# A change to a kernel

A Trainium2 kernel in raw Bass. Each change is traced through the code before it is run; then its result is given, and at the end why.

## The inputs

From the reference program:

~~~python
D_MODEL = 1024
BATCH = 1
SEQ = 256
DEPTH = 1
CONV_DIM = 512
CONV_WIDTH = 3
NSA_HEADS = 8
NSA_KV_GROUPS = 2
NSA_HPG = NSA_HEADS // NSA_KV_GROUPS
NSA_HEAD_DIM = 64
NSA_DIM = NSA_HEADS * NSA_HEAD_DIM
CMP_LEN = 32
CMP_STRIDE = 16
CMP_HIDDEN = 256
SLC_LEN = 64
SLC_TOPN = 8
SLC_FORCE_BONUS = 1e6
WINDOW = 512
NSA_QBLOCK = 64
GDN_HEADS = 4
GDN_HEAD_DIM = 128
GDN_DIM = GDN_HEADS * GDN_HEAD_DIM
GDN_CONV = 4
GDN_CHUNK = 64
N_BRANCH = 3
BRANCH_DIM = 512
IN_SPLITS = (3 * CONV_DIM, NSA_DIM, 6 * NSA_KV_GROUPS * NSA_HEAD_DIM, 3 * NSA_HEADS, 3 * GDN_DIM, GDN_DIM, GDN_HEADS, GDN_HEADS)
D_IN = 3 * CONV_DIM + NSA_DIM + 6 * NSA_KV_GROUPS * NSA_HEAD_DIM + 3 * NSA_HEADS + 4 * GDN_DIM + 2 * GDN_HEADS
MOE_GROUPS = 4
EXPERTS_PER_GROUP = 8
N_EXPERTS = MOE_GROUPS * EXPERTS_PER_GROUP
TOPK_IN_GROUP = 2
EXPERT_FF = 512
MOE_BLOCK = 256
RMS_EPS = 1e-6
NEG_INF = -1e30
DEPTH_2 = 4
N_MIXERS = 4
N_A = (DEPTH_2 + 3) // 4
N_B = (DEPTH_2 + 2) // 4
N_D = DEPTH_2 // 4
def setup_inputs(seed=0):
    out = dict(first_inputs(seed))
    for name, value in second_inputs(seed + 1).items():
        if name != "x":
            out[name + "_2"] = value
    return out
def setup_inputs(seed=0):
    import zlib
    import numpy as np
    out = dict(_drawn_inputs(seed))
    spreads = {}
    factors = {'nsa_qk_gain': 5.988,
     'cmp_pe': 8.0,
     'gdn_out_gain': 4.898,
     'b_gate': 8.0,
     'b_router_group': 5.395,
     'b_router_expert': 4.738,
     'ada_b_2': 5.105,
     'mlstm_norm_2': 8.0,
     'swa_sinks_2': 8.0,
     'hgrn_lower_bounds_2': 6.007,
     'hgrn_norm_2': 8.0,
     'diff_norm_2': 8.0}
    for name, (base, spread) in spreads.items():
        noise = np.random.default_rng([zlib.crc32(name.encode()), seed]).standard_normal(out[name].shape)
        drawn = base * np.exp(spread * noise) if base else spread * noise
        out[name] = __import__('jax').numpy.asarray(drawn.astype(out[name].dtype))
    for name, factor in factors.items():
        out[name] = (out[name] * factor).astype(out[name].dtype)
    return out
~~~

## The kernel

This version passes the check below. Parts that the changes do not touch are left out, as marked.

~~~python
import itertools
import math
from contextlib import ExitStack
import numpy as np
import concourse.bass as bass
from concourse import mybir
F32 = mybir.dt.float32
F32R = mybir.dt.float32r
I32 = mybir.dt.int32
ALU = mybir.AluOpType
ACT = mybir.ActivationFunctionType
AX = mybir.AxisListType
P = 128
BANK = 512
# ... lines 15 to 20 left out
        self.eng, self.sem, self.n = eng, sem, 0
# ... lines 22 to 38 left out
    def sem(self, name):
        self.sems.append(self.nc.alloc_semaphore(f"{self.name}_{name}"))
        return self.sems[-1]
    def sb(self, name, shape, dt=F32):
        return self.ctx.enter_context(self.nc.sbuf_tensor(f"{self.name}_{name}", shape, dt))
# ... lines 44 to 47 left out
    k.nc, k.T, k.NT, k.stop = nc, T, T // P, None
    sb = lambda name, shape: ctx.enter_context(nc.sbuf_tensor(name, shape, F32))
    k.X = sb("X", [P, k.NT, 1024])
# ... lines 51 to 56 left out
    k.ps = ctx.enter_context(nc.psum_tensor("ps", [P, 8, BANK], F32))
# ... lines 58 to 112 left out
    after(pool.affine_select(out=half, in_=half, compare_op=ALU.is_ge, fill=0.0, base=0,
                             pattern=[[-2 * b, P // (2 * b)], [0, b]], channel_multiplier=1))
    after(pool.affine_select(out=half, in_=half, compare_op=ALU.is_ge, fill=0.0, base=b - 1,
                             pattern=[[2 * b, P // (2 * b)], [0, b]], channel_multiplier=-1))
# ... lines 117 to 127 left out
ALPHA = 8 ** 0.25
# ... lines 129 to 135 left out
class Stream:
    def __init__(self, nc, name, plan, unit, shared, raw_at, half_at):
# ... lines 138 to 140 left out
        for part, pieces in plan:
# ... lines 142 to 145 left out
        part = lambda region, at: [i if i is None else region[:, i * unit:(i + 1) * unit] for i in at]
        self.raw, self.hi, self.lo = (part(r, at) for r, at in zip(shared, (raw_at, half_at, half_at)))
        self.landed = [nc.alloc_semaphore(f"{name}_landed{i}") for i in range(slots)]
        self.high, self.split = nc.alloc_semaphore(name + "_high"), nc.alloc_semaphore(name + "_split")
        self.used = nc.alloc_semaphore(name + "_used")
# ... lines 151 to 195 left out
    def lower(self, dve, end):
        while self.lowered < min(end, len(self.pieces)):
# ... lines 198 to 202 left out
            dve.tensor_tensor(p.at(self.lo[m % self.held]), p.at(self.raw[n % self.slots]),
                              p.at(self.hi[m % self.held]).bitcast(F32), ALU.subtract).then_inc(self.split, 1)
# ... lines 205 to 221 left out
def product(pe, out, a_hi, a_lo, b_hi, b_lo, start, stop):
    pe.matmul(out, a_hi, b_hi, start=start, stop=False, skip_group_check=True)
    pe.matmul(out, a_hi, b_lo, start=False, stop=False, skip_group_check=True)
    return pe.matmul(out, a_lo, b_hi, start=False, stop=stop, skip_group_check=True)
# ... lines 226 to 228 left out
    for part in (slice(0, P // 2), slice(P // 2, P)):
        last = pe.matmul(out[part], a[:, part], b, start=start, stop=stop, skip_group_check=True)
# ... lines 231 to 244 left out
    def __init__(self, k, st, parts, x, narrow=(), parted=False):
        self.parted = parted
        self.k, self.S, self.x, self.chunks, self.marks, self.narrow = k, k.stream, x, [], {}, narrow
# ... lines 248 to 268 left out
        S = self.S
# ... lines 270 to 309 left out
        S = self.S
# ... lines 311 to 319 left out
        S = self.S
# ... lines 321 to 328 left out
FT, HID = 2, 2816
N_BLOCKS = HID // (FT * P)
# ... lines 331 to 346 left out
def project(k, name, finish, feature_major=False, also=(), beside=None, between=None, stirs=0, opening=None, taken=None):
    nc, T, ps, S = k.nc, k.T, k.ps, k.stream
# ... lines 349 to 351 left out
    with Stage(nc, name) as st:
# ... lines 353 to 355 left out
        extra = beside(st, drained, also_landed) if beside else {}
# ... lines 357 to 444 left out
ALPHA = 8 ** 0.25
ROPE_THETA = 500000.0
def column_loads(k, A, layer, site):
    c = k.cols
    bias = A["ada_b_2"][layer, site]
# ... lines 450 to 468 left out
def first_hidden(k, name):
    nc, T, NT, ps, S = k.nc, k.T, k.NT, k.ps, k.stream
    with Stage(nc, name) as st:
# ... lines 472 to 499 left out
        def _(act):
            for i in range(8):
                act.activation(full[:, i, :], ps[:, 4 + i // 2, i % 2 * T:(i % 2 + 1) * T], ACT.Identity,
                               scale=k.cols[:, 0, 2, i:i + 1], bias=k.cols[:, 0, 3, i:i + 1]).then_inc(scaled, 1)
# ... lines 504 to 519 left out
    X = k.X[:].rearrange("p t (c n) -> p (t c) n", c=2)
# ... lines 521 to 523 left out
class PastNorm:
    def __init__(self, k, st, A, layer, room=None):
# ... lines 526 to 531 left out
    def scale(self, dve, t):
# ... lines 533 to 542 left out
    S = k.stream
# ... lines 544 to 551 left out
    S = k.stream
# ... lines 553 to 563 left out
    S = k.stream
# ... lines 565 to 571 left out
class EarlyOut:
    SUMS = {(0, 0): 0, (1, 0): 1, (0, 1): 2, (1, 1): 7}
    def __init__(self, k, st, y, woven, layer, turn_banks, free=None):
        self.k, self.S, self.y, self.woven, self.turn_banks = k, k.stream, y, woven, turn_banks
# ... lines 576 to 593 left out
    def pe_products(self, pe, marks):
        k, S = self.k, self.S
        for n, mark in enumerate(marks):
# ... lines 597 to 609 left out
            for kt in (2 * q, 2 * q + 1):
                last = product(pe, k.ps[:, self.sums[t, c], :], k.h_hi[:, kt, at], k.h_lo[:, kt, at], x[0][:, kt, :],
# ... lines 612 to 621 left out
    def dve_splits(self, dve, marks):
        for q in range(2):
# ... lines 624 to 626 left out
            dve.tensor_tensor(self.k.h_lo[:, at, :].rearrange("p k t -> p (k t)"), self.k.ps[:, self.turn_banks[q], :],
                              self.k.h_hi[:, at, :].rearrange("p k t -> p (k t)").bitcast(F32), ALU.subtract
# ... lines 629 to 635 left out
def layer_tail(k, A, layer, y, out):
    nc, T, NT, ps, X, S = k.nc, k.T, k.NT, k.ps, k.X, k.stream
    h_hi, h_lo = k.h_hi, k.h_lo
    o = S.range[f"out{layer}"][0]
    f0, f_end = S.range[f"ffn{layer}"]
    order = block_order()
    final, early, woven = layer == 3, layer != 2, layer % 2
    sum_of = lambda site, t, c: EarlyOut.SUMS[t, c] if woven and not site else 4 + 2 * t + c
    N_ADA = 0 if final else 48
    gate = [k.gates[:, (2 * layer + s) % 3, :] for s in range(2)]
    with Stage(nc, f"t{layer}") as st:
        lnr = st.sb("lnr", [P, 4 if final else 2, 1024])
        silu, hidden = st.sb("silu", [P, NT, FT * P]), st.sb("hidden", [P, NT, FT * P])
        hid_hi, hid_lo = (st.sb(n, [P, 2, FT, T], F32R) for n in ("hid_hi", "hid_lo"))
        full = st.sb("full", [P, 4, T])
# ... lines 651 to 657 stand in the diff
        row_banks, row_summed, row_kept = (5, 6) if woven else (1, 3), st.sem("row_summed"), st.sem("row_kept")
        if final:
            kept, stored, centred = st.sem("kept"), st.sem("stored"), st.sem("centred")
# ... lines 661 to 671 left out
        def _(sp):
            S.send(sp, f0 + 2)
            lines = [A["ln_g_2"][layer, 0], A["ln_b_2"][layer, 0]]
            if final:
# ... lines 676 to 679 left out
            if not final:
# ... lines 681 to 684 left out
            S.send(sp, S.reach(f_end, min(f_end + 2, len(S.pieces))))
            if final:
# ... lines 687 to 693 left out
        def _(pool):
# ... lines 695 to 699 left out
                pool.dma_start(aw[:, m % 4, :], ada_w[s][b * P:(b + 1) * P, third * 1024:(third + 1) * 1024]
                               ).then_inc(ada_landed[m % 4], 16)
            def root(n):
# ... lines 703 to 708 stand in the diff
            root(1)
            for m in range(4, N_ADA):
                fetch(m)
            if not final:
# ... lines 713 to 719 left out
        def _(pe):
            def turn_norm(site, t):
                for i in range(8):
# ... lines 723 to 729 stand in the diff
                        last.then_inc(turned2, 1)
            for q in range(2 * early, 4):
                for i in (2 * q, 2 * q + 1):
# ... lines 733 to 736 left out
            def out_part(t, c, w, a):
                at = slice(t * P, (t + 1) * P)
                for kt in range(a, a + 4):
                    last = product(pe, ps[:, sum_of(0, t, c), :], h_hi[:, kt, at], h_lo[:, kt, at],
                                   w[0][:, kt - a, :], w[1][:, kt - a, :], kt == 0, kt == 7)
                return last
            if early:
                out_part(1, 1, k.early, 0).then_inc(S.used, 1)
                for c in range(2):
                    w = S.take(pe)
                    pe.wait_ge(xs, 2)
                    out_part(0, c, w, 4).then_inc(part, 1)
                    out_part(1, c, w, 4).then_inc(S.used, 1)
            else:
# ... lines 751 to 756 left out
                out_part(0, 0, w, 4).then_inc(part, 1)
# ... lines 758 to 760 left out
                out_part(0, 1, v, 4).then_inc(part, 1)
                out_part(1, 1, w, 0).then_inc(S.used, 1)
                out_part(1, 1, v, 4).then_inc(S.used, 1)
            if layer:
                pe.wait_ge(k.bias_landed[1], 16 * layer)
                for c in range(2):
                    last = pe.matmul(ps[:, row_banks[c], :], k.ones[:], gate[1][:, c * BANK:(c + 1) * BANK], start=True, stop=True)
# ... lines 768 to 773 left out
            def gate_up(b, a):
# ... lines 775 to 777 left out
                for kt in range(a, a + 4):
                    if b == 0:
                        pe.wait_ge(hs, splits_for(max(kt, 1)))
                    for t in range(NT):
                        at = slice(t * P, (t + 1) * P)
                        last = product(pe, ps[:, b % 2 * 2 + t, :], h_hi[:, kt, at], h_lo[:, kt, at],
                                       w[0][:, kt - a, :], w[1][:, kt - a, :], kt == 0, kt == 7)
                last.then_inc(S.used, 1)
            def turn_hidden(b):
                pe.wait_ge(made, b + 1)
                for f in range(FT):
                    for t in range(NT):
# ... lines 790 to 802 stand in the diff
            def column_sums(s, bank):
                for i in range(16):
                    op = narrow(pe, ps[:, bank, i:i + 1], ada[:, s, i * P:(i + 1) * P], k.ones[:, 0:1], True, True)
# ... lines 806 to 812 left out
            for kind, b, a in order[:-2]:
# ... lines 814 to 817 left out
                else:
# ... lines 819 to 821 left out
                    for t in range(NT):
                        for c in range(2):
                            last = down(b, w, t, c)
                    last.then_inc(S.used, 1)
            sums = None
            pe.wait_ge(hid_split, N_BLOCKS - 1)
            w, v = S.take(pe), S.take(pe)
            down(N_BLOCKS - 2, w, 0, 0)
            turn_hidden(N_BLOCKS - 1)
            if not final:
# ... lines 832 to 836 left out
            down(N_BLOCKS - 1, v, 0, 0, sums).then_inc(part, 1)
            down(N_BLOCKS - 2, w, 0, 1, sums)
            down(N_BLOCKS - 1, v, 0, 1).then_inc(part, 1)
# ... lines 840 to 846 stand in the diff
                pe.wait_ge(ada_kept, 1)
                pe.wait_ge(merged, 1)
                turn_norm(1, 0)
# ... lines 850 to 856 left out
        def _(act):
            for q in range(2 * early, 4):
                act.wait_ge(turned, q + 1 - 2 * early)
# ... lines 860 to 862 left out
            def modulated(site):
                for i in range(8):
                    act.wait_ge(turned2, 4 * site + i // 2 + 1)
                    if i >= 4:
                        act.wait_ge(hs, len(SPLITS) * site + splits_for(i - 4))
# ... lines 868 to 873 stand in the diff
                               ).then_inc(ada_kept, 1)
            if layer:
                act.wait_ge(row_summed, 1)
                for c in range(2):
# ... lines 878 to 883 stand in the diff
                kind, b, a = order[n]
                if kind == "GU" and a == 0 and b >= 1:
                    act.wait_ge(hid_turned, b)
                    act.copy(hid_hi[:, (b - 1) % 2].rearrange("p f t -> p (f t)"), ps[:, (b - 1) % 2 * 2, :]
# ... lines 888 to 893 left out
            act.wait_ge(hid_turned, N_BLOCKS)
            act.copy(hid_hi[:, (N_BLOCKS - 1) % 2].rearrange("p f t -> p (f t)"), ps[:, (N_BLOCKS - 1) % 2 * 2, :]
                     ).then_inc(hid_high, 1)
# ... lines 897 to 902 stand in the diff
        @block.vector
        def _(dve):
            after = Chain(dve, step)
            for q in range(2 * early, 4):
                dve.wait_ge(xh, q + 1 - 2 * early)
                at = h_hi[:, 2 * q:2 * q + 2, :].rearrange("p k t -> p (k t)").bitcast(F32)
                dve.tensor_tensor(h_lo[:, 2 * q:2 * q + 2, :].rearrange("p k t -> p (k t)"), ps[:, q + 2 * woven, :], at,
                                  ALU.subtract).then_inc(xs, 1)
            S.lower(dve, o + (5 if early else 4))
            added = 0
            def add(site, t, c):
                nonlocal added
                added += 1
                cols = slice(c * BANK, (c + 1) * BANK)
                dve.tensor_tensor(y[:, t, cols], ps[:, sum_of(site, t, c), :], gate[site][:, cols], ALU.mult
                                  ).then_inc(gated, 1)
                dve.wait_ge(gated, added)
                after(dve.scalar_tensor_tensor(X[:, t, cols], X[:, t, cols], ALPHA, y[:, t, cols], ALU.mult, ALU.add))
# ... lines 921 to 933 stand in the diff
            def divide(site):
                for q, (a, z) in enumerate(SPLITS):
                    at, buf = slice(a, z), full[:, a % 4:a % 4 + z - a, :]
# ... lines 937 to 939 left out
                    dve.tensor_tensor(h_lo[:, at, :], buf, h_hi[:, at, :].bitcast(F32), ALU.subtract
                                      ).then_inc(hs, 1)
            dve.wait_ge(part, 1)
            add(0, 0, 0)
            dve.wait_ge(S.used, o + (3 if early else 2))
            add(0, 1, 0)
            S.lower(dve, f0 + 1)
# ... lines 947 to 960 stand in the diff
            def split_hidden(b):
                dve.wait_ge(hid_high, b + 1)
                dve.tensor_tensor(hid_lo[:, b % 2].rearrange("p f t -> p (f t)"), ps[:, b % 2 * 2, :],
                                  hid_hi[:, b % 2].rearrange("p f t -> p (f t)").bitcast(F32), ALU.subtract
                                  ).then_inc(hid_split, 1)
            for n, (kind, b, a) in enumerate(order):
                S.lower(dve, min(f0 + n + S.held, f_end))
# ... lines 968 to 993 left out
            split_hidden(N_BLOCKS - 1)
            S.lower(dve, f_end + 1)
            def centre_row(t):
                for c in range(2):
                    cols = slice(c * BANK, (c + 1) * BANK)
                    dve.scalar_tensor_tensor(X[:, t, cols], X[:, t, cols], mv[:, 1, t, 0:1], lnr[:, 2, cols],
                                             ALU.subtract, ALU.mult).then_inc(centred, 1)
            def finish_row(t):
                dve.wait_ge(rooted, NT + t + 1)
                for c in range(2):
                    cols = slice(c * BANK, (c + 1) * BANK)
                    dve.wait_ge(centred, 2 * t + c + 1)
                    dve.scalar_tensor_tensor(X[:, t, cols], X[:, t, cols], rs[:, 1, t:t + 1], lnr[:, 3, cols],
                                             ALU.mult, ALU.add).then_inc(kept, 1)
            dve.wait_ge(part, 3)
            add(1, 0, 0)
            dve.wait_ge(part, 4)
            add(1, 0, 1)
            moments(1, 0)
            if final:
                centre_row(0)
                finish_row(0)
            else:
                dve.wait_ge(cols_landed, 16 * len(pairs))
                dve.wait_ge(ada_cols, 1)
                after(add_sums(k, dve, 0, ps[:, 2, 0:16]))
# ... lines 1020 to 1031 stand in the diff
                dve.wait_ge(sums_read, 1)
                merge_columns(k, dve, after, 1)
                S.lower(dve, f_end + 2)
# ... lines 1035 to 1037 left out
class AdaptiveRows:
    def __init__(self, k, name, w, thirds, slots, blocks=range(8)):
# ... lines 1040 to 1042 left out
        self.landed = [nc.alloc_semaphore(f"{name}_landed{i}") for i in range(self.depth)]
        self.added = nc.alloc_semaphore(name + "_added")
# ... lines 1045 to 1059 left out
    def add(self, dve, count=1):
        for _ in range(count):
            n, b = self.done, self.done % self.depth
            kt, third = self.blocks[n // 3], n % 3
            row, at, c = self.slots[b], self.thirds[third], self.cond[:, kt:kt + 1]
            dve.wait_ge(self.landed[b], 16 * (n // self.depth + 1))
            if n >= 3:
                dve.wait_ge(self.added, n - 2)
            if kt == 0:
                op = dve.tensor_scalar(at, row, c, None, ALU.mult)
            else:
                op = dve.scalar_tensor_tensor(at, row, c, at, ALU.mult, ALU.add)
            op.then_inc(self.added, 1)
            self.done += 1
# ... lines 1074 to 1079 left out
        self.k, self.site, self.ada, self.loads = k, site, ada, column_loads(k, A, layer, site)[:-1]
# ... lines 1081 to 1094 left out
        after = Chain(dve, self.step)
# ... lines 1096 to 1105 left out
NG, NE = 4, 8
HB = 256
NP, SL = NG * NE // 2, 64
# ... lines 1109 to 1127 left out
def slot_gates(pe, M, out, perm, v):
    for x in range(4):
        part = slice(x % 2 * SL, (x % 2 + 1) * SL)
# ... lines 1131 to 1145 left out
def route(k, A, M):
    nc, T, NT, ps, S, X = k.nc, k.T, k.NT, k.ps, k.stream, k.X
    N, R = NG * NE, NG + 1
    with Stage(nc, "rt") as st:
        sb = st.sb
# ... lines 1151 to 1155 left out
        asg, both = sb("asg", [P, NT, NG, NE]), sb("both", [P, NT, NG, NE])
# ... lines 1157 to 1175 left out
        def _(pool):
# ... lines 1177 to 1180 left out
            for t in range(NT):
                pool.wait_ge(q["spread"], t + 1)
                pool.tensor_tensor(ss[:, t:t + 1], ss[:, t:t + 1], k.nhalf[:, 0:1], ALU.pow).then_inc(q["rooted"], 1)
# ... lines 1184 to 1218 left out
        def _(act):
# ... lines 1220 to 1226 left out
            for t in range(NT):
                act.wait_ge(q["rooted"], t + 1)
                act.activation(M.h_hi[:, t, :], X[:, t, :], ACT.Copy, scale=ss[:, t:t + 1]).then_inc(q["high"], 1)
            act.wait_ge(q["chosen"], 1)
            act.activation(ex[:], ex[:], ACT.Exp).then_inc(q["raised"], 1)
            for i in range(8):
                act.wait_ge(q["gathered"], i // 2 + 1)
                act.activation(M.hg[0][:, i, :], ps[:, i // 2, i % 2 * 256:(i % 2 + 1) * 256], ACT.Copy,
                               scale=k.wgain[:, i:i + 1])
# ... lines 1236 to 1240 left out
        def _(dve):
            after = Chain(dve, q["step"])
            for t in range(NT):
                dve.wait_ge(q["squared"], t + 1)
                dve.tensor_scalar(ss[:, t:t + 1], ss[:, t:t + 1], 1e-6, None, ALU.add).then_inc(q["spread"], 1)
# ... lines 1246 to 1248 left out
            for t in range(NT):
                dve.wait_ge(q["high"], t + 1)
                dve.scalar_tensor_tensor(M.h_lo[:, t, :], X[:, t, :], ss[:, t:t + 1], M.h_hi[:, t, :].bitcast(F32),
                                         ALU.mult, ALU.subtract).then_inc(q["low"], 1)
# ... lines 1253 to 1294 left out
            gate = M.gate[:].rearrange("p t (g e) -> p t g e", g=NG)
            dve.tensor_tensor(gate, both[:], asg[:], ALU.add).then_inc(q["weighted"], 1)
# ... lines 1297 to 1301 left out
def late_programs(k, A, M, st, kept_sums, flagged, silu_at, prod_at, hid_at):
    nc, NT, ps, S, X = k.nc, k.NT, k.ps, k.stream, k.X
    N, U, FT = NG * NE, 2, 2
# ... lines 1305 to 1424 left out
    def scalar_pass(act, found):
# ... lines 1426 to 1428 left out
        def expert(i, n, m):
            for u in range(U):
# ... lines 1431 to 1434 left out
                act.activation(silu[:, u, :], ps[:, 2 * u, :HB], ACT.Silu).then_inc(silued, 1)
        def program():
            act.wait_ge(rows_turned, 1)
            for i in range(8):
                last = act.activation(xT[:, i, :], ps[:, i // 2, i % 2 * 256:(i % 2 + 1) * 256], ACT.Copy,
                                      scale=k.wgain[:, i:i + 1])
# ... lines 1441 to 1468 left out
def experts(k, A, M):
    nc, NT, ps, S, X = k.nc, k.NT, k.ps, k.stream, k.X
    NF = 4
    y_hi, y_lo = k.last_hi, k.last_lo
    with Stage(nc, "ex") as st:
        silu, prod, hidT = st.sb("silu", [P, BANK]), st.sb("prod", [P, BANK]), st.sb("hidT", [P, NF, P])
        silued, made, turned, copied = (st.sem(n) for n in ("silued", "made", "turned", "copied"))
        raised, kept, spread, added = st.sem("raised"), st.sem("kept"), st.sem("spread"), st.sem("added")
# ... lines 1477 to 1495 left out
        def _(sp):
# ... lines 1497 to 1499 left out
            for n in range(2):
                slot = S.slots - 2 + n
                final = max(m for m in range(len(S.pieces)) if m % S.slots == slot)
                sp.wait_ge(S.used, final + 1)
                N2.send(sp, n + 1)
        @block.tensor
        def _(pe):
# ... lines 1507 to 1520 left out
            def down(p, u):
                w = [S.take(pe), S.take(pe)]
                if u == 0:
                    pe.wait_ge(copied, p + 1)
                    if p == NP - 1:
                        pe.wait_ge(added, 4 * (p - 1))
                    elif p:
                        pe.wait_ge(kept, 2 * p)
                for f in (2 * u, 2 * u + 1):
                    for c in range(2):
                        for h in range(2):
                            part = slice(h * SL, (h + 1) * SL)
                            last = pe.matmul(ps[part, sum_bank(p) + c, :], hidT[:, f, part],
                                             w[h][:, f - 2 * u, c * BANK:(c + 1) * BANK], start=f == 0, stop=f == NF - 1,
                                             skip_group_check=True)
                            if f % 2 == c == 1:
                                last.then_inc(S.used, 1)
            def scatter(p, t):
                if p or t:
                    pe.wait_ge(added, 4 * p + 2 * t)
                for c in range(2):
# ... lines 1542 to 1545 left out
                    pe.matmul(out, at, y_lo[:, cols], start=False, stop=True, skip_group_check=True).then_inc(spread, 1)
# ... lines 1547 to 1614 left out
        def _(act):
            def copy(p):
                act.wait_ge(turned, p + 1)
                if p:
                    act.wait_ge(S.used, ends["down", p - 1])
                act.copy(hidT[:].rearrange("p f s -> p (f s)"), ps[:, 2, :]).then_inc(copied, 1)
            def take(v, j):
# ... lines 1622 to 1626 left out
                else:
                    c = (0, 1, None, 2, 3)[j]
                    for i in (2 * c, 2 * c + 1):
                        last = act.activation(M.hg[v % 2][:, i, :], ps[:, 3, i % 2 * 256:(i % 2 + 1) * 256], ACT.Copy,
                                              scale=k.wgain[:, i:i + 1])
                    last.then_inc(taken, 1)
            def keep(p):
                act.wait_ge(S.used, ends["down", p])
                if p:
                    act.wait_ge(spread, 4 * p)
                act.copy(y_hi, ps[:, 4:6, :].rearrange("p c n -> p (c n)")).then_inc(raised, 1)
            for p in range(NP):
# ... lines 1639 to 1643 left out
                act.wait_ge(S.used, ends["gate", p])
# ... lines 1645 to 1654 left out
            act.activation(k.gates[:, 1, :], ps[:, 0:2, :].rearrange("p c n -> p (c n)"), ACT.Identity,
                           bias=k.ones[:, 0:1])
            found = first_of(act)
            act.wait_ge(S.used, ends["down", NP - 1])
            act.wait_ge(spread, 4 * (NP - 1))
# ... lines 1660 to 1663 left out
        def _(dve):
            def keep(p):
                dve.wait_ge(raised, p + 1)
                for c in range(2):
                    cols = slice(c * BANK, (c + 1) * BANK)
                    dve.tensor_tensor(y_lo[:, cols], ps[:, 4 + c, :], y_hi[:, cols].bitcast(F32),
                                      ALU.subtract).then_inc(kept, 1)
            def add(p, t):
                for c in range(2):
                    cols = slice(c * BANK, (c + 1) * BANK)
                    dve.wait_ge(spread, 4 * p + 2 * t + c + 1)
                    dve.tensor_tensor(X[:, t, cols], X[:, t, cols], ps[:, out_bank(p) + c, :], ALU.add
                                      ).then_inc(added, 1)
# ... lines 1677 to 1707 left out
def moe_block(k, A, site):
    nc, T, NT = k.nc, k.T, k.NT
    N = NG * NE
    with ExitStack() as own:
        sb = lambda name, shape, dt=F32: own.enter_context(nc.sbuf_tensor("moe_" + name, shape, dt))
        M = Kept()
        M.fac, M.flags, M.over, M.count = sb("fac", [P, NP]), sb("flags", [P, 2], I32), sb("over", [P, 1]), sb("count", [P, N])
        M.cum, M.gate, M.late_gate = (sb(n, [P, NT, N]) for n in ("cum", "gate", "late_gate"))
# ... lines 1716 to 1720 left out
        M.site = site
# ... lines 1722 to 1724 left out
def hybrid_plan(A):
    w = A["w_in"][0]
    gate, branch = A["w_gate"][0], A["w_branch"][0]
# ... lines 1728 to 1742 left out
def first_norm(k, A, gain, masks):
    nc, T, NT, ps, S, X = k.nc, k.T, k.NT, k.ps, k.stream, k.X
    with Stage(nc, "fb") as st:
# ... lines 1746 to 1748 left out
        small, squared, spread, rooted = st.sem("small"), st.sem("squared"), st.sem("spread"), st.sem("rooted")
        normed, turned, scaled, hh, hs = (st.sem(n) for n in ("normed", "turned", "scaled", "hh", "hs"))
# ... lines 1751 to 1761 left out
        def _(act):
# ... lines 1763 to 1769 left out
            for i in range(8):
# ... lines 1771 to 1773 left out
                act.activation(full[:, i % 4, :], ps[:, 4 + i // 2, i % 2 * T:(i % 2 + 1) * T], ACT.Copy,
                               scale=gain[:, i:i + 1]).then_inc(scaled, 1)
            S.lift(act, 3)
        @block.gpsimd
        def _(pool):
# ... lines 1779 to 1781 left out
            for t in range(NT):
                pool.wait_ge(spread, t + 1)
                pool.tensor_tensor(ss[:, t:t + 1], ss[:, t:t + 1], k.nhalf[:, 0:1], ALU.pow).then_inc(rooted, 1)
# ... lines 1785 to 1787 left out
        def _(dve):
            for t in range(NT):
                dve.wait_ge(squared, t + 1)
                dve.tensor_scalar(ss[:, t:t + 1], ss[:, t:t + 1], 1e-6, None, ALU.add).then_inc(spread, 1)
            for t in range(NT):
                dve.wait_ge(rooted, t + 1)
                dve.tensor_scalar(h[:, t, :], X[:, t, :], ss[:, t:t + 1], None, ALU.mult).then_inc(normed, 1)
            S.lower(dve, 1)
            for q in range(4):
# ... lines 1797 to 1800 left out
                dve.tensor_tensor(k.h_lo[:, at, :], buf, k.h_hi[:, at, :].bitcast(F32), ALU.subtract).then_inc(hs, 1)
            S.lower(dve, 3)
        @block.tensor
        def _(pe):
            for t in range(NT):
                pe.wait_ge(normed, t + 1)
# ... lines 1807 to 1813 left out
    S = g.S
    for n in range(S.sent, S.reach(g.end, g.end + S.held - 1)):
        before = n - S.slots
# ... lines 1817 to 1821 left out
class GateAndBranch:
    def __init__(self, k, st, parts, x, bias, sg, merged, whole=None, U=None):
        self.k, self.bias, self.sg, self.merged, self.whole, self.U = k, bias, sg, merged, whole, U
# ... lines 1825 to 1847 left out
    def dve_drain(self, dve, c):
# ... lines 1849 to 1855 left out
        r, half, cols = self.where(c)
        if name.startswith("ga"):
            dve.wait_ge(self.bias_landed, 16 * self.bias[r][1])
# ... lines 1859 to 1883 left out
    nc, T, NT, ps, S = k.nc, k.T, k.NT, k.ps, k.stream
# ... lines 1885 to 1888 left out
        sb = st.sb
# ... lines 1890 to 1901 left out
        Sm, wT = sb("S", [P, H, D]), sb("wT", [P, H, P])
# ... lines 1903 to 1926 left out
        bank = lambda i: ps[:, i, :].rearrange("p (h c) -> p h c", h=H)
# ... lines 1928 to 1950 left out
            pool.tensor_tensor(f, f, k.nhalf[:, 0:16], ALU.pow).then_inc(q["rooted"], 1)
# ... lines 1952 to 2294 left out
def sparse_attention(k, A, B, yn, ada):
    nc, T, NT, ps, S = k.nc, k.T, k.NT, k.ps, k.stream
# ... lines 2297 to 2299 left out
    with Stage(nc, "ns") as st:
        sb = st.sb
# ... lines 2302 to 2372 left out
            pool.tensor_tensor(nr[:], nr[:], k.nhalf[:, 0:24], ALU.pow).then_inc(q["rooted"], 1)
# ... lines 2374 to 2501 left out
        def chain_act(act):
# ... lines 2503 to 2513 left out
            for n in range(2):
                act.wait_ge(q["q_turned"], n + 1)
                act.activation(qT[:, 2 * n:2 * n + 2, :].rearrange("p k t -> p (k t)"), ps[:, 4 + n, :], ACT.Copy,
                               scale=D ** -0.5).then_inc(q["q_copied"], 1)
# ... lines 2518 to 2534 left out
            def raise_up(i):
                n, t, heads = units[i]
                act.wait_ge(q["biased"], i + 1)
                for j in range(2):
                    last = act.activation(sc[:, i % 3, j, :(t + 1) * P], sc[:, i % 3, j, :(t + 1) * P], ACT.Exp,
                                          bias=mx[:, i % 3, j:j + 1], accum_out=sm[:, i % 3, j:j + 1])
# ... lines 2541 to 2556 left out
        def chain_dve(dve):
# ... lines 2558 to 2657 left out
            def bias(i):
# ... lines 2659 to 2715 left out
def mix_out(k, A, B, yn, whole, ada):
    nc, T, NT, ps, S, X = k.nc, k.T, k.NT, k.ps, k.stream, k.X
    with Stage(nc, "mx") as st:
# ... lines 2719 to 2727 left out
        part, added = st.sem("part"), st.sem("added")
        mine, bias = k.gates[:, 0, :], A["ada_b_2"]
# ... lines 2730 to 2829 left out
        after = Chain(dve, step)
# ... lines 2831 to 2848 left out
def hybrid_block(k, A, masks, third, first_site):
    nc, NT, T = k.nc, k.NT, k.T
    B = Kept()
    B.router_landed = first_site.sem("router_landed")
    with ExitStack() as own:
        sb = lambda name, shape, dt=F32: own.enter_context(nc.sbuf_tensor("fb_" + name, shape, dt))
# ... lines 2855 to 2860 left out
        with ExitStack() as inner:
# ... lines 2862 to 2868 left out
            with nc.sbuf_tensor("fb_aw", [P, 4, 1024], F32) as aw:
# ... lines 2870 to 2877 left out
                project(k, "sc_in", features_to(k, B.u), True, stirs=8, between=fetches(0, (5, 6, 7, 8, *range(10, 20))),
                        beside=lambda st, drained, landed: adds(*range(1, 11)),
# ... lines 2880 to 2889 left out
                project(k, "gdn_z", tokens_to(k, B.Z), between=fetches(22, (8, 9)),
                        beside=lambda st, drained, landed: adds(0, 1, 2, 3, 4))
# ... lines 2892 to 2905 left out
def mlstm(k, A, y, cos, sin):
    nc, T, NT, ps, S = k.nc, k.T, k.NT, k.ps, k.stream
    H, DK, DV = 4, 128, 256
    with ExitStack() as own:
        sb = lambda name, shape: own.enter_context(nc.sbuf_tensor("ml_" + name, shape, F32))
        qkT = sb("qkT", [P, 8, T])
        bg, norm = sb("bg", [P, 8]), sb("norm", [P, 1024])
        with ExitStack() as brief:
            rope = RopeTables(k, brief, A["positions_2"][0], cos, sin)
            project(k, "ml_qk", features_to(k, qkT), feature_major=True,
                    also=[(bg[:], rows(A["mlstm_b_gate_2"][0])), (norm[:], rows(A["mlstm_norm_2"][0]))] + rope.loads,
                    beside=lambda st, drained, landed: {**rope.steps(st, landed, 2 + len(rope.loads)),
                                                        ("dve", 0): lambda dve: last_adds(k, dve)},
                    taken=(k.x_added, 4))
        with Stage(nc, "ml") as st:
# ... lines 2921 to 2934 left out
            early, half_gated = EarlyOut(k, st, y, None, 0, (2, 3), free=g.end - 1), st.sem("half_gated")
# ... lines 2936 to 3106 left out
                pool.tensor_tensor(sf, sf, k.nhalf[:, :NT * H], ALU.pow).then_inc(q["rooted"], 1)
# ... lines 3108 to 3122 left out
        nc, NT, self.half = k.nc, k.NT, 8
        sb = lambda name, shape, dt=F32: ctx.enter_context(nc.sbuf_tensor("rp_" + name, shape, dt))
# ... lines 3125 to 3164 left out
        self.k, self.S, self.part, self.U, self.preps, self.rotated = k, k.stream, part, U, preps, rotated
        self.units, self.turn_list, self.at, self.turn_at, self.lag = units, turns, at, turn_at, lag
# ... lines 3167 to 3188 left out
        k, S = self.k, self.S
# ... lines 3190 to 3208 left out
        for n, (c, cols, dst, scale) in enumerate(self.preps):
# ... lines 3210 to 3263 left out
        k, S, N = self.k, self.S, self.end - self.first
# ... lines 3265 to 3273 left out
        for n, (c, cols, dst, scale) in enumerate(self.preps):
# ... lines 3275 to 3298 left out
        k, S, N = self.k, self.S, self.end - self.first
# ... lines 3300 to 3303 left out
        after = Chain(dve, self.rope_step)
        for n, (c, cols, dst, scale) in enumerate(self.preps):
# ... lines 3306 to 3325 left out
        after = Chain(dve, self.step)
# ... lines 3327 to 3342 left out
        after = Chain(dve, self.mix_step)
# ... lines 3344 to 3367 left out
def windowed(k, A, cos, sin, y):
    nc, T, NT, S = k.nc, k.T, k.NT, k.stream
    H, G, D = 16, 2, 64
    with Stage(nc, "wa") as st:
        sb = st.sb
# ... lines 3373 to 3381 left out
        units, at = [], []
# ... lines 3383 to 3390 left out
        for u, (score, bias, rise, later, turn, take, apply, store) in {
                1: (39.9, 41.4, 43.9, 43.9, 49.95, 50.45, 51, 52.2), 2: (44.95, 46.5, 49.9, 51.5, 52, 53, 54, 55),
                3: (50.1, 51.5, 52.5, 52.52, 54.2, 55, 56, 56.5), 4: (52.6, 53, 54.5, 55.2, 57, 57, 58, 58.5),
                5: (55.1, 55.5, 55.8, 55.9, 58.2, 58.5, 59, 59.5)}.items():
# ... lines 3395 to 3407 left out
        early = EarlyOut(k, st, y, w, 1, (1, 2))
# ... lines 3409 to 3438 left out
def hgrn(k, A, masks, layer, y):
    nc, T, NT, ps, S = k.nc, k.T, k.NT, k.ps, k.stream
# ... lines 3441 to 3443 left out
    with ExitStack() as own:
        sb = lambda name, shape: own.enter_context(nc.sbuf_tensor("hg_" + name, shape, F32))
# ... lines 3446 to 3451 left out
        def decays(st, drained, landed):
            step, astep, centred, raised = st.sem("d_step"), st.sem("d_astep"), st.sem("centred"), st.sem("d_raised")
            bounded, logged = st.sem("bounded"), st.sem("logged")
            def centre(dve):
# ... lines 3456 to 3523 left out
                dve.tensor_tensor(e1, c1, mid, ALU.subtract).then_inc(q["spread"], 1)
# ... lines 3525 to 3565 left out
                    dve.tensor_tensor(at, at, norm[:], ALU.mult).then_inc(q["normed"], 1)
# ... lines 3567 to 3659 left out
                    pool.tensor_tensor(ss[:, t], ss[:, t], k.nhalf[:, :H], ALU.pow).then_inc(q["rooted"], 1)
# ... lines 3661 to 3670 left out
    nc, T, NT, S = k.nc, k.T, k.NT, k.stream
# ... lines 3672 to 3675 left out
        sb = st.sb
# ... lines 3677 to 3682 left out
        squared, spread, rooted, norm_step = st.sem("squared"), st.sem("spread"), st.sem("rooted"), st.sem("norm_step")
# ... lines 3684 to 3818 left out
def program(nc, A, out):
    T = A["x"].shape[1]
    with ExitStack() as ctx:
        k = persistent(nc, ctx, T)
        masks = ctx.enter_context(nc.sbuf_tensor("masks", [P, 7, P], F32))
        k.gates = ctx.enter_context(nc.sbuf_tensor("gates", [P, 3, 1024], F32))
        k.cols = ctx.enter_context(nc.sbuf_tensor("cols", [P, 2, 4, 8], F32))
# ... lines 3826 to 3851 left out
~~~

## The check

Each version is built for the chip and then run in the instruction-level simulator with its race detector on. The run must end, and the outputs must be finite and agree with the reference within bounds. A version can fail by a data race, a semaphore race, a deadlock, NaN or inf, wrong values, a read of memory that it has not written, or a refusal by the build. The simulator fills memory that was never written with NaN and refuses most reads of bytes that still belong to an earlier tile.

## Change 1, to the kernel above

~~~diff
--- before.py
+++ after.py
@@ -651,7 +651,9 @@
         stats, mv, rs = st.sb("stats", [P, 2, NT, 2, 6]), st.sb("mv", [P, 2, NT, 2]), st.sb("rs", [P, 2, NT])
         turned, xh, xs = st.sem("turned"), st.sem("xh"), st.sem("xs")
         part, gated, step = st.sem("part"), st.sem("gated"), st.sem("step")
-        spread, rooted, normed, turned2 = st.sem("spread"), st.sem("rooted"), st.sem("normed"), st.sem("turned2")
+        spread, rooted, turned2 = st.sem("spread"), st.sem("rooted"), st.sem("turned2")
+        normed, centre, offset = [st.sem(f"normed{t}") for t in range(NT)], st.sb("centre", [P, 2]), st.sem("offset")
+        less = st.sb("less", [P, 2])
         hh, scaled, hs = st.sem("hh"), st.sem("scaled"), st.sem("hs")
         silued, made, hid_turned, hid_high, hid_split = (st.sem(n) for n in ("silued", "made", "hid_turned", "hid_high", "hid_split"))
         rows_landed = st.sem("rows_landed")
@@ -703,6 +705,10 @@
                 pool.wait_ge(spread, n + 1)
                 r = rs[:, n // NT, n % NT:n % NT + 1]
                 pool.tensor_tensor(r, r, k.nhalf[:, 0:1], ALU.pow).then_inc(rooted, 1)
+                if n % NT == 0 and not (final and n):
+                    pool.wait_ge(rooted, n + 1)
+                    pool.tensor_tensor(centre[:, n // NT:n // NT + 1], less[:, n // NT:n // NT + 1], r, ALU.mult
+                                       ).then_inc(offset, 1)
             for m in range(min(4, N_ADA)):
                 fetch(m)
             root(0)
@@ -723,7 +729,7 @@
                     if i == 0 and not site and t == (not early):
                         stir(k, pe, 0, 9)
                     if i % 4 == 0:
-                        pe.wait_ge(normed, 4 * site + 2 * t + i // 4 + 1)
+                        pe.wait_ge(normed[t], 2 * site + i // 4 + 1)
                     at = i % 2 * T + t * P
                     last = pe.transpose(ps[:, turn_bank(i), at:at + P], (y, X)[site][:, t, i * P:(i + 1) * P], k.ident[:])
                     if t == NT - 1 and i % 2 == 1:
@@ -790,13 +796,13 @@
                         last = pe.transpose(ps[:, b % 2 * 2, f * T + t * P:f * T + (t + 1) * P],
                                             hidden[:, t, f * P:(f + 1) * P], k.ident[:])
                 last.then_inc(hid_turned, 1)
-            def down(b, w, t, c, beside=None):
+            def down(b, w, t, c, beside=None, a=0, z=BANK):
                 pe.wait_ge(hid_split, b + 1)
-                at, cols = slice(t * P, (t + 1) * P), slice(c * BANK, (c + 1) * BANK)
+                at, cols = slice(t * P, (t + 1) * P), slice(c * BANK + a, c * BANK + z)
                 for f in range(FT):
                     if beside:
                         next(beside, None)
-                    last = product(pe, ps[:, 4 + 2 * t + c, :], hid_hi[:, b % 2, f, at], hid_lo[:, b % 2, f, at],
+                    last = product(pe, ps[:, 4 + 2 * t + c, a:z], hid_hi[:, b % 2, f, at], hid_lo[:, b % 2, f, at],
                                    w[0][:, f, cols], w[1][:, f, cols], b == 0 and f == 0,
                                    b == N_BLOCKS - 1 and f == FT - 1)
                 return last
@@ -840,7 +846,8 @@
             down(N_BLOCKS - 2, w, 1, 0)
             down(N_BLOCKS - 1, v, 1, 0).then_inc(part, 1)
             down(N_BLOCKS - 2, w, 1, 1).then_inc(S.used, 1)
-            down(N_BLOCKS - 1, v, 1, 1).then_inc(S.used, 1)
+            down(N_BLOCKS - 1, v, 1, 1, a=0, z=HB).then_inc(part, 1)
+            down(N_BLOCKS - 1, v, 1, 1, a=HB, z=BANK).then_inc(S.used, 1)
             if not final:
                 for _ in column_sums(1, 0):
                     pass
@@ -868,6 +875,12 @@
                     act.activation(full[:, i % 4, :], ps[:, turn_bank(i), i % 2 * T:(i % 2 + 1) * T], ACT.Identity,
                                    scale=k.cols[:, 1 - site, 2, i:i + 1], bias=k.cols[:, 1 - site, 3, i:i + 1]
                                    ).then_inc(scaled, 1)
+            def normalise(site):
+                act.wait_ge(offset, site + 1)
+                for c in range(2):
+                    cols = slice(c * BANK, (c + 1) * BANK)
+                    act.activation((y, X)[site][:, 0, cols], X[:, 0, cols], ACT.Identity, scale=rs[:, site, 0:1],
+                                   bias=centre[:, site:site + 1]).then_inc(normed[0], 1)
             def keep_gate(bank, c):
                 act.wait_ge(ada_rows, c + 1)
                 act.activation(slot[0][:, c * BANK:(c + 1) * BANK], ps[:, bank, :], ACT.Identity, bias=k.ones[:, 0:1]
@@ -878,6 +891,7 @@
                     last = act.activation(gate[1][:, c * BANK:(c + 1) * BANK], ps[:, row_banks[c], :], ACT.Identity,
                                           bias=k.ones[:, 0:1])
                 last.then_inc(row_kept, 1)
+            normalise(0)
             modulated(0)
             for n in range(len(order)):
                 S.lift(act, min(f0 + n + S.held, f_end + 1))
@@ -897,6 +911,7 @@
             if not final:
                 keep_gate(3, 0)
                 S.lift(act, f_end + 2)
+                normalise(1)
                 act.wait_ge(merged, 1)
                 modulated(1)
                 keep_gate(6, 1)
@@ -921,13 +936,15 @@
                 after(dve.bn_stats(stats[:, site, t, c, :], X[:, t, cols]))
             def moments(site, t):
                 after(dve.bn_aggr(mv[:, site, t, :], stats[:, site, t]))
+                if t == 0 and not (final and site):
+                    after(dve.tensor_scalar(less[:, site:site + 1], mv[:, site, t, 0:1], -1.0, None, ALU.mult))
                 dve.tensor_scalar(rs[:, site, t:t + 1], mv[:, site, t, 1:2], 1e-5, None, ALU.add).then_inc(spread, 1)
-            def normalise(site, t):
-                dve.wait_ge(rooted, 2 * site + t + 1)
+            def normalise(site):
+                dve.wait_ge(rooted, 2 * site + 2)
                 for c in range(2):
                     cols = slice(c * BANK, (c + 1) * BANK)
-                    dve.tensor_scalar((y, X)[site][:, t, cols], X[:, t, cols], mv[:, site, t, 0:1],
-                                      rs[:, site, t:t + 1], ALU.subtract, ALU.mult).then_inc(normed, 1)
+                    dve.tensor_scalar((y, X)[site][:, 1, cols], X[:, 1, cols], mv[:, site, 1, 0:1],
+                                      rs[:, site, 1:2], ALU.subtract, ALU.mult).then_inc(normed[1], 1)
             def scale_row(t):
                 after(dve.tensor_tensor(X[:, t, :], y[:, t, :], lnr[:, 0, :], ALU.mult))
                 after(dve.tensor_tensor(X[:, t, :], X[:, t, :], lnr[:, 1, :], ALU.add))
@@ -947,14 +964,10 @@
             dve.wait_ge(part, 2)
             add(0, 0, 1)
             moments(0, 0)
-            if not early:
-                normalise(0, 0)
             dve.wait_ge(S.used, o + 4)
             add(0, 1, 1)
             moments(0, 1)
-            if early:
-                normalise(0, 0)
-            normalise(0, 1)
+            normalise(0)
             divide(0)
             ada_done = 0
             dve.wait_ge(rows_landed, 64 if final else 32)
@@ -1020,12 +1033,15 @@
                 merge_columns(k, dve, after, 0).then_inc(merged, 1)
             dve.wait_ge(part, 5)
             add(1, 1, 0)
-            dve.wait_ge(S.used, f_end)
-            add(1, 1, 1)
+            for c in range(2):
+                cols = slice(BANK + c * HB, BANK + (c + 1) * HB)
+                dve.wait_ge(*((S.used, f_end) if c else (part, 6)))
+                after(dve.tensor_tensor(y[:, 1, cols], ps[:, 7, c * HB:(c + 1) * HB], gate[1][:, cols], ALU.mult))
+                after(dve.scalar_tensor_tensor(X[:, 1, cols], X[:, 1, cols], ALPHA, y[:, 1, cols], ALU.mult, ALU.add))
+            after(dve.bn_stats(stats[:, 1, 1, 1, :], X[:, 1, BANK:2 * BANK]))
             moments(1, 1)
             if not final:
-                normalise(1, 0)
-                normalise(1, 1)
+                normalise(1)
                 dve.wait_ge(ada_cols, 2)
                 add_sums(k, dve, 1, ps[:, 0, 0:16]).then_inc(sums_read, 1)
                 divide(1)
~~~

### Trace

1. Hunks in order.
 - Allocation: `normed` becomes a list of two semaphores; new tiles `centre` and `less`, [P, 2] each; new semaphore `offset`.
 - Pool `root(n)`: for n = 0 and 2 (not 2 in the final layer) `centre = less * r`, then `offset` + 1.
 - PE `turn_norm`: waits `normed[t]` for `2 * site + i // 4 + 1`.
 - PE `down`: column range a:z inside the bank.
 - PE last product of t = 1, c = 1: split into columns 0:256 (`part` + 1) and 256:512 (`S.used` + 1).
 - ACT: new `normalise(site)` for row 0, called before `modulated(0)` and, when not final, after `keep_gate(3, 0)`.
 - DVE: `less` made in `moments`; `normalise` keeps row 1 only; early and late row 0 calls go.
 - DVE tail: `add(1, 1, 1)` becomes two 256-column halves of bank 7, then one `bn_stats`.

2. Allocation. Two [P, 2] fp32 tiles add 16 bytes of data per partition, which is small. `HB = 256` is a module name read when the function runs, so its later definition in the file does no harm.

3. Who writes `less` before Pool reads it? `moments(0, 0)` writes `less[:, 0:1]` through `after(...)`, then `tensor_scalar` on `rs` increments `spread`. Pool waits `spread >= 1` for n = 0. For site 1, row 0, the third `spread` belongs to n = 2, and index `n // NT` = 1 matches `less[:, 1:2]`. `Chain` itself is left out; its uses around dependent DVE operations show it as the ordering wrapper. The operands are all SBUF, which Pool may read.

4. Is `rs` complete when Pool multiplies by it? `pool.wait_ge(rooted, n + 1)` follows the pow's increment. `rooted` is 1 at n = 0 and 3 at n = 2, both produced by that same queue. The wait closes the Pool read-after-write.

5. ACT `normalise(0)` waits `offset >= 1`, then reads `X[:, 0]`, `rs[:, 0, 0:1]` and `centre[:, 0:1]`. The value is X*r + (-mean*r), which equals (X - mean)*r. The two halves raise `normed[0]` to 1 and 2; site 1 raises it to 3 and 4. PE asks for 1, 2, then 3, 4. `normed[1]` from DVE counts the same way. No increment from another engine enters either semaphore, so the counts are unambiguous.

6. Can ACT overwrite `y[:, 0]` while DVE still uses it as the gate temporary? In `add(0, 0, 1)` the consuming `scalar_tensor_tensor` is inside `after`, as is the following `bn_stats`, and `moments(0, 0)` comes later. ACT follows `spread`, `rooted` and `offset`, so the old reads precede its write. At site 1 the target is `X[:, 0]` in place; DVE's remaining tail touches only row 1 of X.

7. `scale_row(0)` reads `y[:, 0]` and writes `X[:, 0]`, which ACT now writes and reads. Its call is left out. However DVE runs `divide(0)` after `normalise(0)`; `h_lo` there consumes `full` made by ACT in `modulated`, and ACT's `modulated(0)` waits `turned2`, which PE raises after waiting on `normed[0]`. The exact `scaled` wait in `divide` is not printed, so this chain rests partly on an unseen line; nothing printed contradicts it.

8. Deadlock? DVE's row 1 waits `rooted >= 2`: Pool performs root 0, its multiply, then root 1, with no wait on ACT in between. ACT at `offset` waits for Pool and DVE only. DVE reaches `moments(0, 0)` on `part`, `S.used` and `S.lower`, and the ACT lifts that precede are not changed. For site 1, ACT waits `offset >= 2`, which comes from `moments(1, 0)`, before DVE's `merged`. PE waits `merged` and `ada_kept` ahead of `turn_norm(1, 0)`; `keep_gate(3, 0)` stands before `normalise(1)` on ACT, so that increment is not withheld. In the final layer neither the Pool multiply nor the ACT call for site 1 is made. No cycle shows.

9. `part` counts: 1, 2 from the out projection; 3, 4, 5 from `down(N_BLOCKS - 1, v, ...)` on (0,0), (0,1), (1,0); 6 from the new first half. DVE waits 3, 4, 5, 6. `S.used` still receives one increment for v, now on the second half. Counts agree.

10. Accumulation: the last block has b = 10, so both halves run with start False throughout; only the final f passes stop True. No `first_mm` clears bits, the columns are disjoint, and weight slices `c * BANK + a : c * BANK + z` match `ps[..., a:z]`. Values are right.

11. Bank 7: may DVE read the first half while PE writes the second? The bank is 4 + 2*1 + 1 = 7. PE issues six matmuls into `ps[:, 7, 0:256]`, the last raising `part` to 6, then without any wait on DVE six more into `ps[:, 7, 256:512]`. DVE on c = 0 does `dve.wait_ge(part, 6)` and reads `ps[:, 7, 0:256]` over all 128 partitions. The second group's `S.used` increment is waited only for c = 1. The bytes are disjoint, yet a bank is 512 fp32 and both accesses touch bank 7 in every quadrant.

12. Does anything else order these? PE's call to `down` waits only `hid_split >= b + 1`, already met. DVE's earlier wait is `part >= 5`. So the read at c = 0 and the second-half matmuls have no edge. The Trainium skill's PSUM page says that TensorE writing and VectorE reading one bank × quadrant together raises `PSUM_COLLISION`, disjoint columns included, and that guarding must be by bank rather than by address. The former `dve.wait_ge(S.used, f_end)` before the whole-bank read was that guard.

13. Do timings hide it? DVE may still be in `add(1, 1, 0)` when PE finishes the first half, but that is chance: each of four layers runs this tail, and no wait enforces the gap.

14. Remaining places: the final `bn_stats` over `X[:, 1, 512:1024]` follows both halves through `after`. `sums_read` and `merge_columns` keep their order.

15. Weighing: the row 0 move to ACT is ordered by `offset` and `normed[0]`, and the counts balance. The unordered sharing of bank 7 between PE's second half and DVE's first-half read is the fault that stands, and it should be reported as a PSUM bank conflict. The doubt is whether the detector looks by bank or by bytes, and whether the two overlap in its schedule. The forecast is a data race.

Verdict before the run: it fails with a data race (chance of passing: 24 in 100).

### Result

The version failed with a data race.

~~~text
PsumBankConflict: PSUM bank conflict (core 0): DVE READ(ps) and the earlier PE WRITE(ps) both use PSUM bank 7, partitions 0-31, and nothing orders them: the earlier instruction is PE instruction #5070 and engine DVE is only synchronized with PE instructions through #5064.
Prior Instruction I-10958 :  PE Matmult out=[dt.float32@ps_set+3840:[[4096, 128], [1, 256]]] in=[dt.float32r@ring_hi_set+1792:[[2048, 128], [1, 256]], dt.float32r@t0_hid_lo_set+384:[[1024, 128], [1, 128]]] start_tensor_calc=False stop_tensor_calc=True tile_size=(128, 128) tile_position=(0, 0)  update:S[st_used]++1
Current Instruction I-11677 : DVE TensorTensor wait:S[t0_part]>=6 out=[dt.float32@sb_y_set+1536:[[2048, 128], [1, 256]]] in=[dt.float32@ps_set+3584:[[4096, 128], [1, 256]], dt.float32@gates_set+1536:[[3072, 128], [1, 256]]] op=AluOpType.mult  update:S[t0_step]++1
~~~

## Trying a fix

Steps 11 and 12 found this fault. PE #5070 is the sixth matmul of the second half, at ps+3840 in bank 7; DVE, synchronized only through #5064 by t0_part >= 6, reads ps+3584. PE must wait for that read before its second half.

~~~diff
--- before.py
+++ after.py
@@ -848,4 +848,5 @@
             down(N_BLOCKS - 2, w, 1, 1).then_inc(S.used, 1)
             down(N_BLOCKS - 1, v, 1, 1, a=0, z=HB).then_inc(part, 1)
+            pe.wait_ge(gated, 8)
             down(N_BLOCKS - 1, v, 1, 1, a=HB, z=BANK).then_inc(S.used, 1)
             if not final:
@@ -1037,5 +1038,8 @@
                 cols = slice(BANK + c * HB, BANK + (c + 1) * HB)
                 dve.wait_ge(*((S.used, f_end) if c else (part, 6)))
-                after(dve.tensor_tensor(y[:, 1, cols], ps[:, 7, c * HB:(c + 1) * HB], gate[1][:, cols], ALU.mult))
+                added += 1
+                dve.tensor_tensor(y[:, 1, cols], ps[:, 7, c * HB:(c + 1) * HB], gate[1][:, cols], ALU.mult
+                                  ).then_inc(gated, 1)
+                dve.wait_ge(gated, added)
                 after(dve.scalar_tensor_tensor(X[:, 1, cols], X[:, 1, cols], ALPHA, y[:, 1, cols], ALU.mult, ALU.add))
             after(dve.bn_stats(stats[:, 1, 1, 1, :], X[:, 1, BANK:2 * BANK]))
~~~

Seven calls of add precede the halves, so gated reaches 8 exactly when the first-half read completes, and PE cannot write bank 7 before that. The second read keeps its S.used wait. The new risk is a cycle if DVE's earlier waits need later PE work; cols_landed and the lowering are partly unseen. Earlier normed[0] may also expose a conflict in the left-out turn banks. The order printed makes both unlikely. Chance of passing: 77 in 100.

The patched version passed the check.

The pass confirms that the wait on `gated` orders the first-half read before the second-half matmuls. The check also reported no deadlock and no conflict in the left-out turn banks, both of which the forecast had to judge partly from unprinted lines. The patched version was not run on a chip. The patch cures the fault. The second-half matmuls now wait for that read, and so also for the DVE work that the read itself comes after, such as `add(1, 1, 0)`. "PE must wait" is too strong: a DVE wait on `S.used` for both halves would also order them. "PE cannot write bank 7 before that" holds for the second half alone.

## Why change 1 failed

The deciding rule is in the message and in the Trainium skill's PSUM page: order by bank and quadrant, not by address. Before the change, `dve.wait_ge(S.used, f_end)` stood ahead of `add(1, 1, 1)`, so the read of the bank followed its last write.

A chip would be harmed where the two overlap: a TensorE write beside a VectorE read of one bank and quadrant raises PSUM_COLLISION, disjoint columns included. The overlap itself was not run on a chip.

The trace in hindsight. Steps 11 and 12 decided it. Step 11's "without any wait on DVE" passes over the `hid_split` wait in `down`, which DVE raises and which step 12 names as already met. Step 15 left open "whether the detector looks by bank or by bytes, and whether the two overlap in its schedule"; the message settles the first for the checker, since it names the bank, and makes the second moot, since it reports because nothing orders the pair. Step 7 rested on left-out lines (the `scaled` wait and the `scale_row` calls), and step 3 on the unprinted body of `Chain`. The patched version keeps the ACT row 0 normalisation, `centre`, `less`, `offset` and the `normed` list, and its pass agrees with steps 3 to 8. It also keeps both halves of the last `down`, as steps 9 and 10 count them.

To carry over. When a change splits a PSUM accumulation by columns so that a reader can start on the finished part, check whether the remaining matmuls write the same bank and quadrants; disjoint columns do not make the read safe. Either the read waits for the last write, or the remaining matmuls wait for the read.
